# A change to a kernel

A Trainium2 kernel in raw Bass. Each change is traced through the code before it is run; then its result is given, and at the end why.

## The inputs

From the reference program:

~~~python
D_MODEL = 1024
BATCH = 1
SEQ = 2048
DEPTH = 1
GRID_W = 64
CTX_LEN = 256
M_HEADS = 4
M_HEAD_DIM = D_MODEL // M_HEADS
M_WIDTH = M_HEADS * M_HEAD_DIM
P_GROUPS = 4
P_WIDTH = D_MODEL // 2
P_GROUP_DIM = P_WIDTH // P_GROUPS
POOL_WINDOWS = (2, 4, 8, 16)
CHUNK = 128
N_DIR = 2
N_GATE_COLS = N_DIR * 2 * M_HEADS
N_BRANCH = 2
IN_SIZES = (M_WIDTH, M_WIDTH, M_WIDTH, M_WIDTH, M_WIDTH, N_GATE_COLS, P_WIDTH, P_WIDTH, N_BRANCH * D_MODEL)
IN_WIDTH = sum(IN_SIZES)
EPS = 1e-6
M_INIT = -1e30
kernel_name = 'hybrid_mlstm_pool_flow_block'
_drawn_inputs = setup_inputs
def setup_inputs(seed: int = 0) -> dict:
    key = jax.random.key(seed)
    ks = jax.random.split(key, 20)
    def nrm(k, shape, s):
        return jax.random.normal(k, shape, jnp.float32) * s
    i_b = nrm(ks[8], (DEPTH, N_DIR, 1, M_HEADS), 0.1)
    f_b = jnp.linspace(3.0, 6.0, M_HEADS, dtype=jnp.float32) + nrm(ks[9], (DEPTH, N_DIR, 1, M_HEADS), 0.1)
    return {
        'x': nrm(ks[0], (BATCH, SEQ, D_MODEL), 1.0),
        'c': nrm(ks[1], (BATCH, D_MODEL), 1.0),
        'ctx': nrm(ks[2], (BATCH, CTX_LEN, D_MODEL), 1.0),
        'c_ctx': nrm(ks[3], (D_MODEL,), 1.0),
        'norm_w': 1.0 + nrm(ks[4], (DEPTH, D_MODEL), 0.02),
        'ada_w': nrm(ks[5], (DEPTH, D_MODEL, 3 * D_MODEL), 0.5 * D_MODEL ** -0.5),
        'ada_b': nrm(ks[6], (DEPTH, 3 * D_MODEL), 0.01),
        'in_w': nrm(ks[7], (DEPTH, D_MODEL, IN_WIDTH), D_MODEL ** -0.5),
        'gate_b': jnp.concatenate([i_b, f_b], axis=2).reshape(DEPTH, N_GATE_COLS),
        'head_norm_w': 1.0 + nrm(ks[10], (DEPTH, M_WIDTH), 0.02),
        'pool_w': nrm(ks[11], (DEPTH, P_GROUPS, P_GROUP_DIM, P_GROUP_DIM), P_GROUP_DIM ** -0.5),
        'pool_scale': 1.0 + nrm(ks[12], (DEPTH, P_WIDTH), 0.1),
        'branch_m_w': nrm(ks[13], (DEPTH, M_WIDTH, D_MODEL), M_WIDTH ** -0.5),
        'branch_p_w': nrm(ks[14], (DEPTH, P_WIDTH, D_MODEL), P_WIDTH ** -0.5),
        'out_w': nrm(ks[15], (DEPTH, D_MODEL, D_MODEL), D_MODEL ** -0.5),
        'final_norm_w': 1.0 + nrm(ks[16], (D_MODEL,), 0.02),
    }
def setup_inputs(seed=0):
    import zlib
    import numpy as np
    out = dict(_drawn_inputs(seed))
    spreads = {}
    factors = {'ctx': 22.337,
     'c_ctx': 39.923,
     'norm_w': 8.0,
     'ada_b': 8.0,
     'head_norm_w': 64.0,
     'pool_scale': 5.643,
     'final_norm_w': 8.224}
    for name, (base, spread) in spreads.items():
        noise = np.random.default_rng([zlib.crc32(name.encode()), seed]).standard_normal(out[name].shape)
        drawn = base * np.exp(spread * noise) if base else spread * noise
        out[name] = __import__('jax').numpy.asarray(drawn.astype(out[name].dtype))
    for name, factor in factors.items():
        out[name] = (out[name] * factor).astype(out[name].dtype)
    return out
~~~

## The kernel

This version passes the check below. Parts that the changes do not touch are left out, as marked.

~~~python
import numpy as np
from contextlib import ExitStack
import concourse.bass as bass
from concourse import mybir
from concourse.alu_op_type import AluOpType as ALU
FP32 = mybir.dt.float32
FP32R = mybir.dt.float32r
ACT = mybir.ActivationFunctionType
P = 128
D = 1024
KT = D // P
SEQ, CTX = 2048, 256
# ... lines 13 to 18 left out
HD = D // HEADS
# ... lines 20 to 22 left out
EPS = 1e-6
# ... lines 24 to 26 left out
NGATE = 16
# ... lines 28 to 31 left out
TQ = 512
NTQ = SEQ // TQ
VW = HD + 2
# ... lines 35 to 37 left out
def hybrid_block(nc, x, c, ctx, c_ctx, norm_w, ada_w, ada_b, in_w, gate_b, head_norm_w, pool_w,
                 pool_scale, branch_m_w, branch_p_w, out_w, final_norm_w, out):
    x, ctx, out = x[0], ctx[0], out[0]
    def scratch(name, shape):
        return nc.dram_tensor(name, shape, FP32, kind="Internal").ap()
    gates_d = scratch("gates_d", (NGATE, TOK))
    qk_d = scratch("qk_d", (HEADS, 2, HB, P, NCH, 2, P))
    vk_d = scratch("vk_d", (NCH, HEADS, P, 3, HD))
    s_d = scratch("s_d", (HEADS, NX, P, P))
    ends_d = scratch("ends_d", (2, 2, HEADS * NCH))
    mprev_d = scratch("mprev_d", (2, HEADS * NCH))
    negm_d = scratch("negm_d", (2, NCH, HEADS, P))
    cols_d = scratch("cols_d", (P, 2, NCH, NQ, HEADS))
    u_d = scratch("u_d", (KT, P, SEQ))
    gm_d = scratch("gm_d", (KT, P, SEQ))
    gp_d = scratch("gp_d", (KT, P, SEQ))
    xe_d = scratch("xe_d", (2, P, KT, SEQ // 2))
    p_d = scratch("p_d", (PG, P, SEQ))
    zp_d = scratch("zp_d", (PG, P, SEQ))
# ... lines 57 to 62 stand in the diff
        def sem(name):
            return top.enter_context(nc.semaphore(name))
        def keep(name, shape, dt=FP32):
            return top.enter_context(nc.sbuf_tensor(name, shape, dt))
        ident = keep("ident", [P, P])
        vcol = keep("vcol", [P, 64])
        mgate = keep("mgate", [P, KT])
        bank = [top.enter_context(nc.psum_tensor(f"bank{n}", [P, TQ], FP32)) for n in range(2)]
# ... lines 71 to 74 left out
        bank += [top.enter_context(nc.psum_tensor(f"bank{n}", [P, TQ], FP32)) for n in range(6, 8)]
# ... lines 76 to 78 left out
        xlate = [late.enter_context(nc.sbuf_tensor(f"xlate{n}", [P, KT, HALF], FP32R, side="right")) for n in range(2)]
# ... lines 80 to 84 left out
        def xn(part, k, t0, w):
# ... lines 86 to 90 left out
        AS = 128
# ... lines 92 to 100 left out
        with ExitStack() as ph:
            def sb(name, shape, dt=FP32):
                return ph.enter_context(nc.sbuf_tensor(name, shape, dt))
# ... lines 104 to 106 left out
            XS, YS, GS = 9, 2, 8
# ... lines 108 to 128 left out
            x_loaded = [sem1(f"x_loaded{n}") for n in range(XS)]
# ... lines 130 to 152 left out
            def _(pool):
                nc.gpsimd.memset(ident[:, :], 0.0).then_inc(ident_made, 1)
# ... lines 155 to 167 left out
            def _(pe):
# ... lines 169 to 172 left out
                def modulation(n):
# ... lines 174 to 176 left out
                    for k in range(KT):
                        mm = pe.matmul(bank[6 + n % 2][0:2, 0:AS], sc[:, k, :], aw[:, n % WS1, k, :],
                                       start=(k == 0), stop=(k == KT - 1))
                    mm.then_inc(aw_used, 1)
                def turn_row(n):
                    pe.wait_ge(row_made, n + 1)
                    for t in range(TS):
                        f = n * TS + t
                        mm = pe.transpose(bank[1][:, 2 * f:2 * f + 2], mrow[:, n % 2, t * P:(t + 1) * P], ident[0:2, 0:2])
# ... lines 186 to 191 left out
                for g, (w, t0, kind, _) in enumerate(groups):
                    for j in range(KT):
# ... lines 194 to 197 left out
                        for r in range(w):
                            n = first[g] + r
                            mm = pe.matmul(bank[2 + m % 2][:, r * P:(r + 1) * P], xt[:, n % XS, j * P:(j + 1) * P],
# ... lines 201 to 243 left out
            def _(dve):
# ... lines 245 to 254 left out
                def scales(g):
# ... lines 256 to 270 left out
                    for n in range(a, b):
                        dve.tensor_scalar(diag[:, n % GS, :], ident[:, :], rstd[:, n:n + 1], None,
                                          ALU.mult).then_inc(diag_made, 1)
# ... lines 274 to 288 left out
                for a in range(2):
                    dve.tensor_tensor(modB[:, :, a], mod[:, 0:KT, a], vcol[:, VR["ada"]:VR["ada"] + KT],
                                      ALU.add)
                    last = dve.tensor_tensor(sc1[:, :, a], mod[:, KT:2 * KT, a],
                                             vcol[:, VR["ada"] + KT:VR["ada"] + 2 * KT], ALU.add)
                last.then_inc(mod_dve, 1)
                dve.wait_ge(mod_dve, 1)
                for a in range(2):
                    dve.scalar_tensor_tensor(out=modA[:, :, a], in0=sc1[:, :, a], scalar=1.0,
                                             in1=vcol[:, VR["norm"]:VR["norm"] + KT], op0=ALU.add,
                                             op1=ALU.mult).then_inc(mod_dve, 1)
# ... lines 300 to 316 left out
                dve.tensor_tensor(mgate[:, :], mod[:, 2 * KT:3 * KT, 0],
                                  vcol[:, VR["ada"] + 2 * KT:VR["ada"] + 3 * KT], ALU.add).then_inc(mod_dve, 1)
                dve.wait_ge(mod_dve, 4)
                dve.tensor_scalar(mgate[:, :], mgate[:, :], 0.5, None, ALU.mult).then_inc(mod_dve, 1)
# ... lines 321 to 324 left out
        wh = weights.enter_context(nc.sbuf_tensor("wh", [P, 2, KT, P], FP32R))
        wl = weights.enter_context(nc.sbuf_tensor("wl", [P, 2, KT, P], FP32R))
        wpair = wraw[:, :, :, :].rearrange("p a k f -> p (a k f)").rearrange("p (k f) -> p k f", k=KT)
        pair_loaded = sem("pair_loaded")
        HC = HEADS * NCH
        with ExitStack() as ph:
            def sb(name, shape, dt=FP32):
                return ph.enter_context(nc.sbuf_tensor(name, shape, dt))
# ... lines 333 to 362 left out
            gpieces = [(0, CTX)] + [(CTX + TQ * n, TQ) for n in range(NTQ)]
# ... lines 364 to 368 left out
            y_copied = sem("y_copied"); turned = sem("turned")
            turned_read = sem("turned_read"); v_hi = sem("v_hi")
# ... lines 371 to 377 stand in the diff
            PIECES = [(u, t, kind, t0, w) for u, (t, kind) in enumerate(UNITS)
                      for t0, w in ([cpiece] if kind in "kv" else []) + xpieces]
            NU, NPC = len(UNITS), len(PIECES)
# ... lines 381 to 387 left out
            assert NU % 2 == 0 and NPC % 4 == 0 and nqk[-1] % 2 == 0 and ntr[-1] % 2 == 0 and nk[-1] % 2 == 0
# ... lines 389 to 395 left out
            def _(sp):
                def scan_pair():
                    sp.wait_ge(w_hi, HEADS * NU + 2)
                    sp.wait_ge(w_lo, HEADS * NU + 2)
                    sp.dma_start(wpair, in_v[:, :, O0:O0 + 2 * P]).then_inc(pair_loaded, 16)
                def tile(i, u):
                    t, kind = UNITS[u % NU]
                    first_col, per_head = OFF[kind]
                    sp.wait_ge(w_hi, i * NU + (u + 1))
                    sp.wait_ge(w_lo, i * NU + (u + 1))
# ... lines 406 to 408 left out
                def store_turned(i, m):
# ... lines 410 to 415 left out
                    else:
                        for part in (1, 0):
                            sp.dma_start(vk_d[c0:c0 + cw, i, :, part, t * P:(t + 1) * P].rearrange("c p f -> p c f"),
                                         f32(vs[:, nv[m] % 2, 0:cw, part])).then_inc(v_stored[nv[m] % 2], 16)
# ... lines 420 to 449 left out
            def _(pool):
# ... lines 451 to 455 left out
                for d in range(2):
                    for k, dst in ((0, gi[d]), (1, gf[d])):
                        r = 2 * HEADS * d + HEADS * k
                        pool.dma_start(dst[:, :], gates_d[r:r + HEADS, :].rearrange("h (c t) -> (h c) t", t=P))\
# ... lines 460 to 481 left out
                for part in range(2):
# ... lines 483 to 489 stand in the diff
                pe.sem_inc(turned, 2)
                def turn(i, m):
# ... lines 492 to 498 left out
                    for b in range(w // P):
                        mm = pe.transpose(bank[4 + r % 2][:, b * P:(b + 1) * P],
                                          ymaj[:, r % 2, b * P:(b + 1) * P], ident[:, :])
                    mm.then_inc(turned, 1)
                def turn_rows():
                    pe.wait_ge(r_act, 8)
                    for d in range(2):
                        for q in range(NQ):
                            mm = pe.transpose(bank[6 + d][:, q * HC:(q + 1) * HC], gq[d][:, q, :], ident[0:HC, 0:HC])
                        mm.then_inc(q_turned, 1)
                pe.wait_ge(g_lo, 1)
                for n, (t0, w) in enumerate(gpieces):
                    if n >= 2:
                        pe.wait_ge(g_row, n - 1)
                    for k in range(KT):
                        for n3, (a, b) in enumerate(((wgh, 0), (wgh, 1), (wgl, 0))):
                            mm = pe.matmul(bank[6 + n % 2][0:NGATE, 0:w], a[:, k, :], xn(b, k, t0, w),
                                           start=(k == 0 and n3 == 0), stop=(k == KT - 1 and n3 == 2))
                    mm.then_inc(g_done, 1)
                def body(i, ahead):
                    for m, (u, t, kind, t0, w) in enumerate(PIECES):
                        if m == 0 or PIECES[m - 1][0] != u:
                            pe.wait_ge(w_hi, i * NU + (u + 1 + 2))
                            pe.wait_ge(w_lo, i * NU + (u + 1 + 2))
                        pe.wait_ge(piece_read, i * NPC + (m + 1))
                        for k in range(KT):
                            for n, (a, b) in enumerate(((wh, 0), (wh, 1), (wl, 0))):
                                mm = pe.matmul(bank[m % 4][:, 0:w], a[:, u % 2, k, :], xn(b, k, t0, w),
                                               start=(k == 0 and n == 0), stop=(k == KT - 1 and n == 2))
                        mm.then_inc(piece_done, 1)
# ... lines 529 to 534 left out
            def _(act):
                act.sem_inc(w_hi, 2)
                def turned_hi(i, m):
                    u, t, kind, t0, w = PIECES[m]
                    if kind == "v":
# ... lines 540 to 542 left out
                        act.activation(vs[:, a % 2, 0:cw, 0, :],
                                       bank[4 + r % 2][:, 0:w].rearrange("p (c t) -> p c t", t=P),
                                       ACT.Copy).then_inc(v_hi, 1)
                def split_hi(i, u):
                    if isinstance(i, int) and i == HEADS - 1 and u >= NU:
                        act.wait_ge(pair_loaded, 16)
                        act.wait_ge(piece_done, i * NPC + unit_end(u - 2))
                        act.activation(wh[:, u % 2], wpair[:, :, (u - NU) * P:(u - NU + 1) * P], ACT.Copy).then_inc(w_hi, 1)
                        return
                    act.wait_ge(w_loaded[u % 2], i * (16 * NU // 2) + 16 * (u // 2 + 1))
                    if u >= 2:
                        act.wait_ge(piece_done, i * NPC + unit_end(u - 2))
                    act.activation(wh[:, u % 2], wraw[:, u % 2], ACT.Copy).then_inc(w_hi, 1)
                def decay_logs():
# ... lines 557 to 560 left out
                    for d in range(2):
                        act.activation(gm[d][:, :], gt[d][:, :], ACT.Exp, scale=-1.0).then_inc(r_act, 1)
# ... lines 563 to 580 left out
                def body(i, ahead):
                    for m, (u, t, kind, t0, w) in enumerate(PIECES):
                        scale = HD ** -0.5 if kind == "k" else 1.0
                        if kind in "qk":
                            a, cw = nqk[m], w // P
                            act.wait_ge(piece_done, i * NPC + (NPC + m + 1))
                            if kind == "k":
                                act.wait_ge(turned, i * ntr[-1] + (ntr[m] + 1))
                                act.activation(ymaj[:, ntr[m] % 2, 0:w], bank[m % 4][:, 0:w], ACT.Copy,
                                               scale=scale).then_inc(y_copied, 1)
# ... lines 591 to 739 left out
        with ExitStack() as ph:
            def sb(name, shape, dt=FP32):
                return ph.enter_context(nc.sbuf_tensor(name, shape, dt))
# ... lines 743 to 746 left out
            NHALF = NL // 2
            QS, KS, VS, SS = 4, 3, 4, 4
# ... lines 749 to 799 left out
            XBANK, YBANK, SBANK = bank[4], bank[5], bank[6:8]
# ... lines 801 to 803 left out
            PIECES = [(trip, 2 * n + e, kind, e, tq) for trip in range(NTRIP)
# ... lines 805 to 844 left out
            def _(sp):
# ... lines 846 to 894 left out
                def store_h(l):
                    n, h, d = STEPS[l]
                    sp.wait_ge(fin, 5 * (l + 1))
                    dst = h_d if l < NHALF else hsum_d
# ... lines 899 to 958 left out
            def _(pe):
# ... lines 960 to 966 left out
                def score(l, n):
                    b, ka, qa = SCORES[n]
                    mm = pe.matmul(SBANK[l % 2][:, 0:P], k_t[:, l % KS, b, ka, :], q_t[:, l % QS, b, qa, :],
# ... lines 970 to 972 left out
                def update(s, L, V, ubank):
                    pe.wait_ge(ek_hi, s + 1)
                    pe.wait_ge(ek_lo, s + 1)
                    for b in range(HB):
                        for n, (e_, va) in enumerate(((ek_h, 0), (ek_h, 1), (ek_l, 0))):
                            mm = pe.matmul(ubank[:, b, 0:VW], e_[:, L, b * P:(b + 1) * P],
# ... lines 979 to 1000 left out
                def piece_matmul(x):
# ... lines 1002 to 1013 left out
                    a, part = ((wh, 0), (wh, 1), (wl, 0))[n]
                    mm = pe.matmul(bank[m % 2][:, :], a[:, u % 2, k, :], xlate[part][:, k, tq * TQ:(tq + 1) * TQ],
# ... lines 1016 to 1246 left out
            def _(pool):
# ... lines 1248 to 1263 left out
                def inverse_counts(axis, length, w):
                    cnt = [min(n + w - w // 2, length) - max(n - w // 2, 0) for n in range(length)]
                    link(pool.memset(icnt[:, axis, 0:length], 1.0 / w))
                    for n in range(length):
                        if cnt[n] != w:
                            last = pool.memset(icnt[:, axis, n:n + 1], 1.0 / cnt[n])
# ... lines 1270 to 1274 left out
                def row_sums(src, dst, w):
                    step = 1
                    while step < w:
# ... lines 1278 to 1283 left out
                        src, dst, step = dst, src, 2 * step
                    return src, dst
                def col_sums(src, dst, w):
                    step, nr = 1, GRID_H // PARTS
                    while step < w:
# ... lines 1289 to 1294 left out
                        src, dst, step = dst, src, 2 * step
# ... lines 1296 to 1333 left out
        with ExitStack() as ph:
            def sb(name, shape, dt=FP32):
                return ph.enter_context(nc.sbuf_tensor(name, shape, dt))
# ... lines 1337 to 1342 left out
            hw_row = sb("hw_row", [P, D])
            fn_row = sb("fn_row", [P, D])
            hsum = sb("hsum", [P, QT, D])
# ... lines 1346 to 1356 left out
            gmt = sb("gmt", [P, 2, TQ])
            gpt = sb("gpt", [P, 2, TQ])
# ... lines 1359 to 1365 stand in the diff
            hss = sb("hss", [P, 4, 2, HEADS])
# ... lines 1367 to 1373 stand in the diff
            h_dve = sem("h_dve"); h_act = sem("h_act"); h_turned = sem("h_turned"); y_made = sem("y_made5")
            y_hi = sem("y_hi"); y_lo = sem("y_lo")
            mix_loaded = [sem(f"mix_loaded{n}") for n in range(2)]
            mix_hi = sem("mix_hi"); mix_lo = sem("mix_lo"); mix_done = sem("mix_done")
            yp_made = sem("yp_made"); yp_hi = sem("yp_hi"); yp_lo = sem("yp_lo")
# ... lines 1379 to 1386 stand in the diff
            M0, T_O = KT // 2, KT // 2 + KT
            W_PAST, PAIRS_PAST = W_BEFORE + NT, 16 * (NT // 2)
            SRC = {"m": branch_m_w[0].rearrange("(j p) n -> p j n", p=P),
# ... lines 1390 to 1395 stand in the diff
            def weight(T):
                s = T % 3
                return (wh[:, s], wl[:, s]) if s < 2 else (wh_c[:, :, :], wl_c[:, :, :])
# ... lines 1399 to 1407 left out
            def _(sp):
                def tile(T):
                    i, t = T // NT5, T % NT5
# ... lines 1411 to 1415 left out
                    else:
                        m, n = ("m", t - M0) if t < T_O else ("o", t - T_O)
# ... lines 1418 to 1442 left out
                def residual_x(i, q):
                    if i:
                        sp.wait_ge(o_stored[q], 16 * i)
                    sp.dma_start(xo[:, q, :], x[i * TQ + q * P:i * TQ + (q + 1) * P, :]).then_inc(x_loaded, 16)
                def store(i, q):
                    sp.wait_ge(o_ready, i * QT + q + 1)
                    sp.dma_start(out[i * TQ + q * P:i * TQ + (q + 1) * P, :], xo[:, q, :]).then_inc(o_stored[q], 16)
                sp.dma_start(pw[:, :, :], pool_w[0].rearrange("g c n -> c g n")).then_inc(rows_loaded[0], 16)
# ... lines 1451 to 1453 left out
                sp.dma_start(hw_row[:, :], head_norm_w[0].partition_broadcast(P)).then_inc(rows_loaded[1], 16)
# ... lines 1455 to 1462 left out
                tile(3)
# ... lines 1464 to 1469 stand in the diff
                        if T + 4 < NTQ * NT5:
# ... lines 1471 to 1479 left out
                        elif t < T_O:
# ... lines 1481 to 1487 left out
                            if i + 1 < NTQ and n >= KT - 2:
                                pooled(i + 1, n - (KT - 2))
                        elif i + 1 < NTQ:
                            n = t - T_O
# ... lines 1492 to 1505 left out
                for q in range(QT):
                    sp.wait_ge(o_stored[q], 16 * NTQ)
            @block.tensor
            def _(pe):
                def turn_hidden(i, q):
# ... lines 1511 to 1514 left out
                    for j in range(KT):
                        mm = pe.transpose(bank[4 + j // 4][:, (j % 4) * P:(j % 4 + 1) * P],
                                          hsum[:, q, j * P:(j + 1) * P], ident[:, :])
                    mm.then_inc(h_turned, 1)
                def group(i, g):
# ... lines 1520 to 1526 left out
                    for n, (a, b) in enumerate(((pw_h, mix_h), (pw_h, mix_l), (pw_l, mix_h))):
                        mm = pe.matmul(bank[2 + g % 2][:, :], a[:, g, :], b[:, g % 2, :], start=(n == 0), stop=(n == 2))
                    mm.then_inc(mix_done, 1)
                def products(dst, w, b, col, kt, ready):
                    for k in range(kt):
                        ready(k)
                        for r, (a, c) in enumerate(((0, 0), (0, 1), (1, 0))):
                            mm = pe.matmul(dst[:, :], w[a][:, k, col:col + P], b[c][:, k, :],
                                           start=(k == 0 and r == 0), stop=(k == kt - 1 and r == 2))
                    mm.then_inc(unit_done, 1)
# ... lines 1537 to 1539 left out
                def pooled_unit(i, n):
                    T = i * NT5 + n // 2
# ... lines 1542 to 1547 left out
                    def ready(k):
                        if n == 0:
                            pe.wait_ge(yp_hi, i * PG + k + 1)
                            pe.wait_ge(yp_lo, i * PG + k + 1)
                    w = [as_pair(a) for a in weight(T)]
                    products(bank[2 + n % 2], w, (yp_h, yp_l), n % 2 * P, PG, ready)
                def hidden_unit(i, n):
                    weights_ready(i * NT5 + M0 + n)
# ... lines 1556 to 1562 stand in the diff
                            pe.wait_ge(y_lo, (i + 1) * QT)
                    products(bank[n % 2], weight(i * NT5 + M0 + n), (y_h, y_l), 0, KT, ready)
# ... lines 1565 to 1593 stand in the diff
                            turn_hidden(i, TURN_P[n // 2])
                    for n in range(KT):
                        hidden_unit(i, n)
                    for n in range(KT):
                        if i + 1 < NTQ and n in GROUP:
                            group(i + 1, GROUP[n])
# ... lines 1600 to 1608 stand in the diff
                    act.wait_ge(w_loaded[T % 2], LOADS_BEFORE + 16 * (T // 2 + 1))
                    if T >= 3:
                        act.wait_ge(unit_done, last_unit(T - 3))
                    act.activation(weight(T)[0], wraw[:, T % 2], ACT.Copy).then_inc(w_hi, 1)
                def squares(i, q):
# ... lines 1614 to 1621 left out
                    act.activation(hss[:, 2, q % 2], hss[:, 1, q % 2], ACT.Sqrt).then_inc(h_act, 1)
                def hidden_hi(i, q):
                    act.wait_ge(y_made, i * QT + q + 1)
                    if i:
                        act.wait_ge(unit_done, (i - 1) * NU + 2 * KT)
                    act.activation(y_h[:, :, q * P:(q + 1) * P], yt[:, :, :], ACT.Copy).then_inc(y_hi, 1)
                def pooled_hi(i, g):
# ... lines 1629 to 1632 left out
                    act.activation(mix_h[:, g % 2], mixt[:, g % 2], ACT.Copy).then_inc(mix_hi, 1)
                def branch_hi(i, g):
                    act.wait_ge(yp_made, i * PG + g + 1)
                    if i:
                        act.wait_ge(unit_done, (i - 1) * NU + KT)
                    act.activation(yp_h[:, g], ypt[:, :], ACT.Copy).then_inc(yp_hi, 1)
                def merged_hi(i, n):
                    act.wait_ge(m_made, i * KT + n + 1)
# ... lines 1641 to 1654 stand in the diff
                    s = (slice(0, D - P), slice(D - P, D))[part]
                    act.activation(junk_o[:, s], xo[:, q, s], ACT.Square,
                                   accum_out=oss[:, 0, part * QT + q:part * QT + q + 1]).then_inc(o_act, 1)
# ... lines 1658 to 1663 stand in the diff
                pooled_hi(0, 1)
                branch_hi(0, 0)
# ... lines 1666 to 1669 left out
                squares(0, 0)
                branch_hi(0, 3)
# ... lines 1672 to 1679 stand in the diff
                            if i == 0:
                                if t + 1 < QT:
                                    squares(0, t + 1)
                                hidden_hi(0, t)
                            else:
                                if t == 0:
                                    hidden_hi(i, 1)
                                    for q in range(QT):
                                        out_square(i - 1, 0, q)
                                if t == 1:
                                    for q in range(QT):
                                        out_square(i - 1, 1, q)
                                if t == 2:
                                    out_root(i - 1)
                                if t in TURN_P:
                                    hidden_hi(i, TURN_P[t])
                        elif t < T_O:
# ... lines 1697 to 1704 stand in the diff
                                if n in GROUP:
                                    branch_hi(i + 1, GROUP[n])
                                if n in NORM:
                                    squares(i + 1, NORM[n])
                                if n - 1 in TURN_O:
                                    hidden_hi(i + 1, TURN_O[n - 1])
# ... lines 1711 to 1720 stand in the diff
                    dve.wait_ge(w_hi, W_PAST + T + 1)
                    h, l = weight(T)
                    dve.tensor_tensor(l, wraw[:, T % 2], f32(h), ALU.subtract).then_inc(w_lo, 1)
                def norms(i, q):
                    t, L = i * QT + q, q % 2
                    dve.wait_ge(h_act, t * (HEADS + 1) + HEADS)
                    dve.tensor_scalar(hss[:, 1, L], hss[:, 0, L], 1.0 / HD, EPS, ALU.mult, ALU.add).then_inc(h_dve, 1)
                    dve.wait_ge(h_act, t * (HEADS + 1) + HEADS + 1)
                    dve.reciprocal(hss[:, 3, L], hss[:, 2, L]).then_inc(h_dve, 1)
                    dve.wait_ge(h_dve, t * HSTEP + 2)
                    for h in range(HEADS):
                        s = slice(h * HD, (h + 1) * HD)
                        dve.scalar_tensor_tensor(out=hsum[:, q, s], in0=hsum[:, q, s], scalar=hss[:, 3, L, h:h + 1],
                                                 in1=hw_row[:, s], op0=ALU.mult, op1=ALU.mult).then_inc(h_dve, 1)
                def gate_hidden(i, q):
# ... lines 1736 to 1741 left out
                    for b in range(2):
                        half = dve.tensor_tensor(yt[:, 4 * b:4 * b + 4], bank[4 + b][:, :].rearrange("p (j t) -> p j t", t=P),
                                                 ut[:, q % 2, 4 * b:4 * b + 4], ALU.mult)
                    half.then_inc(y_made, 1)
                def branch(i, g):
# ... lines 1747 to 1751 left out
                    dve.scalar_tensor_tensor(out=ypt[:, :], in0=bank[2 + g % 2][:, :],
                                             scalar=vcol[:, VR["pool"] + g:VR["pool"] + g + 1], in1=zpt[:, g % 2],
                                             op0=ALU.mult, op1=ALU.mult).then_inc(yp_made, 1)
                def gate_pooled(i, n):
                    dve.wait_ge(unit_done, i * NU + n + 1)
# ... lines 1757 to 1759 left out
                    dve.scalar_tensor_tensor(out=mp_[:, n], in0=gpt[:, n % 2], scalar=1.0, in1=bank[2 + n % 2][:, :],
                                             op0=ALU.add, op1=ALU.mult).then_inc(p_gated, 1)
                def merge(i, n):
                    c = i * KT + n
                    dve.wait_ge(unit_done, i * NU + KT + n + 1)
# ... lines 1765 to 1768 left out
                    dve.scalar_tensor_tensor(out=mm_[:, :], in0=gmt[:, n % 2], scalar=1.0, in1=bank[n % 2][:, :],
                                             op0=ALU.add, op1=ALU.mult).then_inc(m_gated, 1)
                    dve.wait_ge(m_gated, c + 1)
                    dve.wait_ge(p_gated, c + 1)
                    dve.tensor_tensor(mm_[:, :], mm_[:, :], mp_[:, n], ALU.add).then_inc(m_made, 1)
                def merged_lo(i, n):
                    c = i * KT + n
                    dve.wait_ge(m_hi, c + 1)
# ... lines 1777 to 1788 stand in the diff
                    dve.tensor_tensor(oss[:, 3, 0:QT], oss[:, 0, 0:QT], oss[:, 0, QT:2 * QT], ALU.add).then_inc(o_dve, 1)
                    dve.wait_ge(o_dve, i * 3 + 1)
                    dve.tensor_scalar(oss[:, 1, 0:QT], oss[:, 3, 0:QT], 1.0 / D, EPS, ALU.mult, ALU.add).then_inc(o_dve, 1)
                    dve.wait_ge(o_act, a + 2 * QT + 1)
                    dve.reciprocal(oss[:, 3, QT:2 * QT], oss[:, 2, 0:QT]).then_inc(o_dve, 1)
                    dve.wait_ge(o_dve, i * 3 + 3)
                def out_norm(i, q):
                    dve.scalar_tensor_tensor(out=xo[:, q], in0=xo[:, q], scalar=oss[:, 3, QT + q:QT + q + 1], in1=fn_row[:, :],
                                             op0=ALU.mult, op1=ALU.mult).then_inc(o_ready, 1)
# ... lines 1798 to 1802 left out
                dve.wait_ge(rows_loaded[1], 16)
                dve.tensor_scalar(hw_row[:, :], hw_row[:, :], 0.25, None, ALU.mult).then_inc(rows_ready, 1)
                branch(0, 3)
                dve.wait_ge(rows_ready, 1)
                norms(0, 0)
# ... lines 1808 to 1815 stand in the diff
                            if i == 0:
                                gate_pooled(0, 2 * t)
# ... lines 1818 to 1821 left out
                            else:
                                if t == 0:
                                    residual(i - 1, KT - 1)
                                    gate_hidden(i, 1)
                                if t == 2:
                                    out_stats(i - 1)
# ... lines 1828 to 1833 left out
                        elif t < T_O:
                            n = t - M0
                            if i and n < 2:
# ... lines 1837 to 1848 stand in the diff
                                if n in NORM:
                                    norms(i + 1, NORM[n])
# ... lines 1851 to 1860 stand in the diff
                def hidden_lo(i, q):
                    pool.wait_ge(y_hi, i * QT + q + 1)
# ... lines 1863 to 1880 left out
                for i in range(1, NTQ):
# ... lines 1882 to 1911 left out
~~~

## The check

Each version is built for the chip and then run in the instruction-level simulator with its race detector on. The run must end, and the outputs must be finite and agree with the reference within bounds. A version can fail by a data race, a semaphore race, a deadlock, NaN or inf, wrong values, a read of memory that it has not written, or a refusal by the build. The simulator fills memory that was never written with NaN and refuses most reads of bytes that still belong to an earlier tile.

## Change 1, to the kernel above

~~~diff
--- before.py
+++ after.py
@@ -57,6 +57,7 @@
     mix_d = scratch("mix_d", (PG, P, SEQ))
     h_d = scratch("h_d", (NX, P, D))
     hsum_d = scratch("hsum_d", (NX, P, D))
+    gate_d = scratch("gate_d", (KT, P))
     in_v = in_w[0].rearrange("(j p) n -> p j n", p=P)
     ada_v = ada_w[0].rearrange("(j p) n -> p j n", p=P)
     with ExitStack() as top:
@@ -371,7 +372,7 @@
             kt_stored = [sem(f"kt_stored{n}") for n in range(2)]
             v_stored = [sem(f"v_stored{n}") for n in range(2)]
             pz_stored = [sem(f"pz_stored{n}") for n in range(2)]
-            tz_made = sem("tz_made"); xe_stored = sem("xe_stored")
+            tz_made = sem("tz_made"); xe_stored = sem("xe_stored"); gate_stored = sem("gate_stored")
             UNITS = [(t, kind) for t in range(HB) for kind in "qkv"] + [(0, "p"), (0, "s")]
             OFF = {"q": (Q0, HD), "k": (K0, HD), "v": (V0, HD), "p": (POOL0, P), "s": (ZP0, P)}
             cpiece, xpieces = (0, CTX), [(CTX + TQ * n, TQ) for n in range(NTQ)]
@@ -483,7 +484,10 @@
                     pool.dma_start(xe_d[part], f32(xearly[part][:, :, CTX:CTX + HALF])).then_inc(xe_stored, 16)
                 pool.wait_ge(negm_st, 16 * 2 * HEADS)
                 pool.wait_ge(cols_st, 32)
+                pool.dma_start(gate_d.rearrange("j p -> p j"), mgate[:, :],
+                               allow_slow_non_contiguous=True).then_inc(gate_stored, 16)
                 pool.wait_ge(xe_stored, 32)
+                pool.wait_ge(gate_stored, 16)
             @block.tensor
             def _(pe):
                 pe.sem_inc(piece_done, NPC)
@@ -1359,7 +1363,8 @@
             mm_ = sb("merged_m", [P, TQ])
             m_h = sb("m_h", [P, KT, TQ], FP32R)
             m_l = sb("m_l", [P, KT, TQ], FP32R)
-            of = sb("of", [P, 2, TQ])
+            og = sb("og", [P, QT, P])
+            gate_row = sb("gate_row", [P, D])
             xo = sb("xo", [P, QT, D])
             junk_h = sb("junk_h", [P, HD], mybir.dt.bfloat16)
             junk_o = sb("junk_o", [P, D], mybir.dt.bfloat16)
@@ -1367,7 +1372,7 @@
             oss = sb("oss", [P, 4, 2 * QT])
             mp_ = hsum[:, :, :].rearrange("p q f -> p (q f)").rearrange("p (n t) -> p n t", t=TQ)
             unit_done = sem("unit_done")
-            rows_loaded = [sem(f"rows_loaded{n}") for n in range(3)]; rows_ready = sem("rows_ready")
+            rows_loaded = [sem(f"rows_loaded{n}") for n in range(4)]; rows_ready = sem("rows_ready")
             pw_hi = sem("pw_hi"); pw_lo = sem("pw_lo")
             h_loaded = [sem(f"h_loaded{n}") for n in range(QT)]
             u_loaded = [sem(f"u_loaded{n}") for n in range(2)]
@@ -1379,8 +1384,8 @@
             gm_loaded = [sem(f"gm_loaded{n}") for n in range(2)]
             gp_loaded = [sem(f"gp_loaded{n}") for n in range(2)]
             p_gated = sem("p_gated"); m_gated = sem("m_gated"); m_made = sem("m_made"); m_hi = sem("m_hi"); m_lo = sem("m_lo")
-            of_made = sem("of_made"); o_turned = sem("o_turned"); x_loaded = sem("x5_loaded")
-            x_added = sem("x_added"); o_act = sem("o_act"); o_dve = sem("o_dve"); o_ready = sem("o_ready")
+            o_read = sem("o_read"); tail_done = sem("tail_done"); x_loaded = sem("x5_loaded")
+            x_added = sem("x_added"); o_act = sem("o_act"); tail_act = sem("tail_act"); o_dve = sem("o_dve"); o_ready = sem("o_ready")
             o_stored = [sem(f"o_stored{n}") for n in range(QT)]
             UNITS = [(m, n) for m in "pmo" for n in range(KT)]
             NU, NT5 = len(UNITS), KT // 2 + 2 * KT
@@ -1390,6 +1395,8 @@
                    "p": branch_p_w[0].rearrange("(j p) n -> p j n", p=P),
                    "o": out_w[0].rearrange("(j p) n -> p j n", p=P)}
             HSTEP = 2 + HEADS
+            FIRST = [bank[0], bank[6], bank[7], bank[0]]
+            LAST = [bank[1], bank[6], bank[7], bank[2]]
             def last_unit(T):
                 i, t = T // NT5, T % NT5
                 return i * NU + (2 * t + 2 if t < M0 else t + KT // 2 + 1)
@@ -1464,6 +1471,7 @@
                 hidden(0, 3)
                 hidden_gate(0, 1)
                 sp.dma_start(fn_row[:, :], final_norm_w.partition_broadcast(P)).then_inc(rows_loaded[2], 16)
+                sp.dma_start(gate_row[:, :], gate_d.rearrange("j p -> (j p)").partition_broadcast(P)).then_inc(rows_loaded[3], 16)
                 for i in range(NTQ):
                     for t in range(NT5):
                         T = i * NT5 + t
@@ -1556,7 +1564,7 @@
                     if n >= 2:
                         pe.wait_ge(m_gated, i * KT + n - 1)
                     elif i:
-                        pe.wait_ge(of_made, (i - 1) * KT + KT - 1 + n)
+                        pe.wait_ge(o_read, (i - 1) * KT + KT - 1 + n)
                     def ready(k):
                         if n == 0 and k == 0:
                             pe.wait_ge(y_hi, (i + 1) * QT)
@@ -1565,29 +1573,38 @@
                 def output_unit(i, n):
                     weights_ready(i * NT5 + T_O + n)
                     if n >= 2:
-                        pe.wait_ge(of_made, i * KT + n - 1)
+                        pe.wait_ge(o_read, i * KT + n - 1)
                     else:
                         pe.wait_ge(m_gated, i * KT + KT - 1 + n)
-                    def ready(k):
-                        if n == 0:
+                    w = weight(i * NT5 + T_O + n)
+                    def part(dst, k, q):
+                        at = slice(q * P, (q + 1) * P)
+                        for r, (a, c) in enumerate(((m_h, 0), (m_h, 1), (m_l, 0))):
+                            mm = pe.matmul(dst[:, at], a[:, k, at], w[c][:, k, :],
+                                           start=(k == 0 and r == 0), stop=(k == KT - 1 and r == 2))
+                        return mm
+                    last = (i, n) == (NTQ - 1, KT - 1)
+                    rest, dst = range(QT), LAST if last else [bank[n % 2]] * QT
+                    if n == 0:
+                        for k in range(KT):
                             pe.wait_ge(m_hi, i * KT + k + 1)
                             pe.wait_ge(m_lo, i * KT + k + 1)
-                    products(bank[n % 2], weight(i * NT5 + T_O + n), (m_h, m_l), 0, KT, ready)
-                def turn_output(i, n):
-                    pe.wait_ge(of_made, i * KT + n + 1)
-                    if i * KT + n >= 2:
-                        pe.wait_ge(x_added, i * KT + n - 1)
-                    for q in range(QT):
-                        mm = pe.transpose(bank[6 + n % 2][:, q * P:(q + 1) * P], of[:, n % 2, q * P:(q + 1) * P], ident[:, :])
-                    mm.then_inc(o_turned, 1)
+                            for q in range(QT - 1):
+                                part(FIRST[q], k, q)
+                        rest = range(QT - 1, QT)
+                    for q in rest:
+                        for k in range(KT):
+                            mm = part(dst[q], k, q)
+                        if last:
+                            mm.then_inc(tail_done, 1)
+                    if not last:
+                        mm.then_inc(unit_done, 1)
                 pe.wait_ge(pw_lo, 1)
                 for g in range(PG):
                     group(0, g)
                 for i in range(NTQ):
                     for n in range(KT):
                         pooled_unit(i, n)
-                        if i and n == 0:
-                            turn_output(i - 1, KT - 1)
                         if i == 0 and n % 2 == 1:
                             turn_hidden(0, n // 2)
                         elif i and n % 2 == 1 and n // 2 in TURN_P:
@@ -1600,9 +1617,6 @@
                         if i + 1 < NTQ and n in TURN_O:
                             turn_hidden(i + 1, TURN_O[n])
                         output_unit(i, n)
-                        if n >= 1:
-                            turn_output(i, n - 1)
-                turn_output(NTQ - 1, KT - 1)
             @block.scalar
             def _(act):
                 def split_hi(T):
@@ -1641,14 +1655,9 @@
                     if i and n == 0:
                         act.wait_ge(unit_done, i * NU)
                     act.activation(m_h[:, n], mm_[:, :], ACT.Copy).then_inc(m_hi, 1)
-                def output(i, n):
-                    act.wait_ge(unit_done, i * NU + 2 * KT + n + 1)
-                    if i * KT + n >= 2:
-                        act.wait_ge(o_turned, i * KT + n - 1)
-                    act.activation(of[:, n % 2], bank[n % 2][:, :], ACT.Copy,
-                                   scale=mgate[:, n:n + 1]).then_inc(of_made, 1)
                 def out_square(i, part, q):
-                    act.wait_ge(x_added, i * KT + (KT - 1, KT)[part])
+                    tail = q if part and i == NTQ - 1 else 0
+                    act.wait_ge(x_added, i * KT + (KT - 1, KT)[part] + tail)
                     c = i * (2 * QT + 1) + part * QT + q
                     if c:
                         act.wait_ge(o_act, c)
@@ -1658,6 +1667,9 @@
                 def out_root(i):
                     act.wait_ge(o_dve, i * 3 + 2)
                     act.activation(oss[:, 2, 0:QT], oss[:, 1, 0:QT], ACT.Sqrt).then_inc(o_act, 1)
+                def tail_root(q):
+                    act.wait_ge(o_dve, (NTQ - 1) * 3 + 3 * q + 2)
+                    act.activation(oss[:, 2, q:q + 1], oss[:, 1, q:q + 1], ACT.Sqrt).then_inc(tail_act, 1)
                 act.wait_ge(rows_loaded[0], 16)
                 act.activation(pw_h[:, :, :], pw[:, :, :], ACT.Copy).then_inc(pw_hi, 1)
                 pooled_hi(0, 0)
@@ -1672,8 +1684,6 @@
                 for i in range(NTQ):
                     for t in range(NT5):
                         T = i * NT5 + t
-                        if i and t == 0:
-                            output(i - 1, KT - 1)
                         if T + 2 < NTQ * NT5:
                             split_hi(T + 2)
                         if t < M0:
@@ -1697,8 +1707,6 @@
                             merged_hi(i, t - M0)
                         else:
                             n = t - T_O
-                            if n >= 1:
-                                output(i, n - 1)
                             if i + 1 < NTQ:
                                 if n in SPLIT:
                                     pooled_hi(i + 1, SPLIT[n])
@@ -1711,10 +1719,11 @@
                 i = NTQ - 1
                 for q in range(QT):
                     out_square(i, 0, q)
-                output(i, KT - 1)
+                out_square(i, 1, 0)
                 for q in range(QT):
-                    out_square(i, 1, q)
-                out_root(i)
+                    if q + 1 < QT:
+                        out_square(i, 1, q + 1)
+                    tail_root(q)
             @block.vector
             def _(dve):
                 def split_lo(T):
@@ -1777,12 +1786,41 @@
                     dve.wait_ge(m_made, c + 1)
                     dve.tensor_tensor(m_l[:, n], mm_[:, :], f32(m_h[:, n]), ALU.subtract).then_inc(m_lo, 1)
                 def residual(i, n):
-                    dve.wait_ge(o_turned, i * KT + n + 1)
+                    c = i * KT + n
+                    dve.wait_ge(unit_done, i * NU + 2 * KT + n + 1)
+                    s = slice(n * P, (n + 1) * P)
+                    if c:
+                        dve.wait_ge(x_added, c)
+                    if n == 0:
+                        for q in range(QT):
+                            read = dve.tensor_tensor(og[:, q, :], FIRST[q][:, q * P:(q + 1) * P], gate_row[:, s], ALU.mult)
+                        read.then_inc(o_read, 1)
+                    else:
+                        dve.tensor_tensor(og[:, :, :], bank[n % 2][:, :].rearrange("p (q f) -> p q f", f=P),
+                                          gate_row[:, s].unsqueeze(1).broadcast_to([P, QT, P]), ALU.mult).then_inc(o_read, 1)
                     if n == 0:
                         dve.wait_ge(x_loaded, 16 * QT * (i + 1))
-                    s = slice(n * P, (n + 1) * P)
-                    dve.tensor_tensor(xo[:, :, s], bank[6 + n % 2][:, :].rearrange("p (q f) -> p q f", f=P),
-                                      xo[:, :, s], ALU.add).then_inc(x_added, 1)
+                    dve.wait_ge(o_read, c + 1)
+                    dve.tensor_tensor(xo[:, :, s], og[:, :, :], xo[:, :, s], ALU.add).then_inc(x_added, 1)
+                def tail_residual(q):
+                    c, s = NTQ * KT - 1 + q, slice(D - P, D)
+                    dve.wait_ge(tail_done, q + 1)
+                    if q == 0:
+                        dve.wait_ge(x_added, c)
+                    dve.tensor_tensor(og[:, q, :], LAST[q][:, q * P:(q + 1) * P], gate_row[:, s],
+                                      ALU.mult).then_inc(o_read, 1)
+                    dve.wait_ge(o_read, c + 1)
+                    dve.tensor_tensor(xo[:, q, s], og[:, q, :], xo[:, q, s], ALU.add).then_inc(x_added, 1)
+                def tail_stats(q):
+                    c = (NTQ - 1) * 3 + 3 * q
+                    dve.wait_ge(o_act, (NTQ - 1) * (2 * QT + 1) + QT + q + 1)
+                    dve.tensor_tensor(oss[:, 3, q:q + 1], oss[:, 0, q:q + 1], oss[:, 0, QT + q:QT + q + 1],
+                                      ALU.add).then_inc(o_dve, 1)
+                    dve.wait_ge(o_dve, c + 1)
+                    dve.tensor_scalar(oss[:, 1, q:q + 1], oss[:, 3, q:q + 1], 1.0 / D, EPS, ALU.mult, ALU.add).then_inc(o_dve, 1)
+                    dve.wait_ge(tail_act, q + 1)
+                    dve.reciprocal(oss[:, 3, QT + q:QT + q + 1], oss[:, 2, q:q + 1]).then_inc(o_dve, 1)
+                    dve.wait_ge(o_dve, c + 3)
                 def out_stats(i):
                     a = i * (2 * QT + 1)
                     dve.wait_ge(o_act, a + 2 * QT)
@@ -1808,8 +1846,6 @@
                 for i in range(NTQ):
                     for t in range(NT5):
                         T = i * NT5 + t
-                        if i and t == 0:
-                            residual(i - 1, KT - 2)
                         if T + 2 < NTQ * NT5:
                             split_lo(T + 2)
                         if t < M0:
@@ -1837,12 +1873,13 @@
                                 out_norm(i - 1, n + 2)
                             if i == 0 and n == 0:
                                 dve.wait_ge(rows_loaded[2], 16)
+                                dve.wait_ge(rows_loaded[3], 16)
                             merge(i, n)
                             merged_lo(i, n)
                         else:
                             n = t - T_O
-                            if n >= 2:
-                                residual(i, n - 2)
+                            if n >= 1:
+                                residual(i, n - 1)
                             if i + 1 < NTQ:
                                 if n in GROUP:
                                     branch(i + 1, GROUP[n])
@@ -1851,10 +1888,11 @@
                                 if n - 1 in TURN_O:
                                     gate_hidden(i + 1, TURN_O[n - 1])
                 i = NTQ - 1
-                residual(i, KT - 2)
-                residual(i, KT - 1)
-                out_stats(i)
+                tail_residual(0)
                 for q in range(QT):
+                    if q + 1 < QT:
+                        tail_residual(q + 1)
+                    tail_stats(q)
                     out_norm(i, q)
             @block.gpsimd
             def _(pool):
~~~

### Trace

1. The hunks in order.
 - DRAM scratch `gate_d` (8,128) is added.
 - Semaphore `gate_stored` is added in phase 2.
 - The pool queue stores `mgate` to `gate_d` and waits 16.
 - Buffer `of` [P,2,512] goes. `og` [P,4,128] and `gate_row` [P,1024] come.
 - `rows_loaded` grows to 4. `of_made` and `o_turned` go. `o_read`, `tail_done` and `tail_act` come.
 - `FIRST` and `LAST` bank lists are added. SP loads `gate_row`.
 - `hidden_unit` waits on `o_read`.
 - `output_unit` makes token-major products. `turn_output` is removed.
 - ACT loses `output` and gains a per-q tail. DVE gets a new `residual`, `tail_residual` and `tail_stats`, and the residual calls shift from n-2 to n-1.

2. The gate row. DVE writes `mgate` in phase 1 and finishes with the 0.5 scaling. The pool DMA is in a later phase's block, and the `with ExitStack() as ph` phases separate the two; the block boundary lines are left out. The store puts mgate[p,j] at gate_d[j,p], so flat index j*128+p is feature j*128+p. SP then broadcasts "(j p)" to 128 partitions, and `gate_row[:, n*P:(n+1)*P]` is the gate for unit n. The pool waits `gate_stored` 16 before leaving phase 2, so the DRAM bytes exist before phase 5. The destination has 4-byte runs, 1024 descriptors in all, which is slow but far below any count limit. DVE waits `rows_loaded[3]` at i=0, n=0 of the merges, ahead of residual(0,0). The values are right and ordered.

3. Space. `of` was 4096 bytes per partition; `og` is 2048 and `gate_row` 4096, so growth is 2048. The total cannot be formed from the printed lines. Phase 5 has a net gain of two semaphores and phase 2 of one.

4. Matmul orientation. `pe.matmul(dst[:, at], a[:, k, at], w[c][:, k, :])` gives lhsT.T @ rhs: tokens on partitions, 128 features on the free axis. The terms are m_h·w_h, m_h·w_l and m_l·w_h, the same three products as before. The old path computed features by tokens, scaled per feature and transposed. The new result needs no transpose, and the gate becomes a free-axis multiply. The arithmetic agrees.

5. Do the accumulation groups clear one another? For n=0, q=0,1,2 are interleaved over k in bank 0, 6 and 7, one open group per bank. q=3 starts in bank 0 after q=0 has had k=7. The Trainium skill's PSUM page says that a first matmul clears bits over the bank and not data, so the finished q=0 columns stay. For n≥1 the four groups run one after another, each closed before the next start; in all but the last unit (i=3, n=7) they run in one bank. No open sum is cut.

6. Are the banks free? Unit n=0 waits `m_gated` i*8+7, which frees bank 0 after merge n=6. Unit 1 waits i*8+8, which frees bank 1. Unit 2 waits `o_read` i*8+1, given by residual(i,0) after its last read of bank 0, 6 or 7. Unit 7 at i=1 waits 14, given by residual(1,5), which read bank 1. `hidden_unit(1,0)` waits 7 (residual(0,6), bank 0) and `hidden_unit(1,1)` waits 8 (residual(0,7), bank 1). With the transposes gone, the printed phase 5 lines use banks 6 and 7 only through `FIRST` and `LAST`.

7. The last unit, i=3, n=7. It waits `o_read` 30, given by residual(3,5), so bank 1 is free. Banks 6 and 7 were read by residual(3,0). Bank 2 was last read by gate_pooled(3,6); merges wait `p_gated` up to 32 on DVE, before those residuals. DVE meanwhile reads bank 0 for residual(3,6). In the tail DVE reads LAST[q] while PE writes LAST[q+1]: banks 1, 6, 7 and 2 are all distinct. No same-bank pair arises.

8. Who misses the `unit_done` that unit (3,7) does not give? The largest split wait is T=79: last_unit(76) = 72+21 = 93, and unit (3,6) brings 95. merged_hi(3,0) needs 72. DVE reaches only residual(3,6), which needs 72+16+7 = 95. The tail uses `tail_done`. Nothing visible needs 96.

9. DVE order and deadlock. At output step n, DVE runs split_lo(T+2), then residual(i,n-1). The split needs ACT's split_hi, which waits for unit n-1. Unit n-1 needs residual(i,n-3), issued two steps earlier. PE runs group and turn for step n before output n, and DVE's branch follows residual(i,n-1), whose unit precedes that group on PE. At t=0 of the next i, residual(i-1,7) comes before gate_hidden(i,1), and its unit is already required by the split. No cycle.

10. residual(i,0) now comes at n=1, one step earlier, and waits `x_loaded` 64*(i+1). Could SP issue that load too late? SP's output branch is `elif i + 1 < NTQ`, so x for i=3 cannot be issued there; the exact call is left out. SP at step T prefetches T+4, and DVE has already split T+2 before the residual, so SP can pass that step without the residual. The question closes on the visible structure.

11. Counts of `residual`. c=0: `o_read` 1, add, `x_added` 1. c=12: waits `x_added` 12, `o_read` 13, then `x_added` 13. c=30: 31 and 31. The `og` reuse is guarded by `x_added` c, and the read after write by `o_read` c+1. Each multiply has one PSUM input and one SBUF input, which VectorE may take.

12. Tail counts. tail_residual(0): c=31, waits `x_added` 31, `o_read` 32, `x_added` 32; q=3 gives 35. out_square(3,1,q) waits 24+8+q = 32+q. `o_act` starts at 27; part 0 gives 31, and part 1 gives 32+q, exactly what tail_stats waits. `o_dve` runs 10, 11, 12 for q=0; tail_root waits 11, the reciprocal waits `tail_act` 1, and then the wait is 12. For q=3, c=18 and the last value is 21. ACT's out_square(3,1,q+1) needs tail_residual(q+1), which DVE issues before tail_stats(q), so neither blocks.

13. Same-engine hazards in the tail. out_norm(3,q) reads xo columns written by tail_residual(q); the `o_act` wait orders them through ACT's wait on `x_added`. The scalar it reads follows the wait on c+3. ACT writes oss[:,0,QT+q+1] while DVE reads index QT+q: separate bytes. For i≤2, out_square keeps tail 0 and waits i*8+7 or i*8+8. All increments on each new compute semaphore come from one engine in order.

14. The riskiest new access is the last unit's write of banks 1, 6, 7 and 2 beside DVE reads. It is closed by `pe.wait_ge(o_read, i * KT + n - 1)` and by one bank per q with `tail_done`. What remains is the 2 KiB of growth and the unseen allocation lines. The forecast is a pass.

Verdict before the run: it passes the check (chance of passing: 86 in 100).

### Result

The version passed the check. It also gave the right result on a Trainium2 chip.

## Why change 1 passed

A near version failed with a data race:

~~~text
PsumBankConflict: PSUM bank conflict (core 0): DVE READ(bank1) and the earlier PE WRITE(bank1) both use PSUM bank 1, partitions 0-31, and nothing orders them: the earlier instruction is PE instruction #14055 and engine DVE is only synchronized with PE instructions through #14035.
Prior Instruction I-27835 :  PE Matmult out=[dt.float32@bank1_set+128:[[512, 128], [1, 128]]] in=[dt.float32r@wl_set+1792:[[2048, 128], [1, 128]], dt.float32r@m_h_set+3200:[[4096, 128], [1, 128]]] start_tensor_calc=False stop_tensor_calc=False tile_size=(128, 128) tile_position=(0, 0) 
[cut]
~~~

From that version to this one:

~~~diff
--- before.py
+++ after.py
@@ -1397,4 +1397,5 @@
             HSTEP = 2 + HEADS
             FIRST = [bank[0], bank[6], bank[7], bank[0]]
+            LAST = [bank[1], bank[6], bank[7], bank[2]]
             def last_unit(T):
                 i, t = T // NT5, T % NT5
@@ -1583,5 +1584,6 @@
                                            start=(k == 0 and r == 0), stop=(k == KT - 1 and r == 2))
                         return mm
-                    rest = range(QT)
+                    last = (i, n) == (NTQ - 1, KT - 1)
+                    rest, dst = range(QT), LAST if last else [bank[n % 2]] * QT
                     if n == 0:
                         for k in range(KT):
@@ -1593,8 +1595,8 @@
                     for q in rest:
                         for k in range(KT):
-                            mm = part(bank[n % 2], k, q)
-                        if (i, n) == (NTQ - 1, KT - 1):
+                            mm = part(dst[q], k, q)
+                        if last:
                             mm.then_inc(tail_done, 1)
-                    if (i, n) != (NTQ - 1, KT - 1):
+                    if not last:
                         mm.then_inc(unit_done, 1)
                 pe.wait_ge(pw_lo, 1)
@@ -1806,5 +1808,5 @@
                     if q == 0:
                         dve.wait_ge(x_added, c)
-                    dve.tensor_tensor(og[:, q, :], bank[(KT - 1) % 2][:, q * P:(q + 1) * P], gate_row[:, s],
+                    dve.tensor_tensor(og[:, q, :], LAST[q][:, q * P:(q + 1) * P], gate_row[:, s],
                                       ALU.mult).then_inc(o_read, 1)
                     dve.wait_ge(o_read, c + 1)
~~~

The easiest place to break is the last output unit (3,7), the only one whose pieces DVE reads before the whole unit is done. PE adds `tail_done` after each `q` and goes straight on to the next, so DVE reads piece q while PE writes piece q+1.

In the near version every piece stood in `bank[(KT - 1) % 2]`, bank 1. The message fits: the PE write at `bank1_set+128` with `m_h_set+3200` (6·512+128) is q=1, k=6. The DVE read is likely that of q=0, released by `tail_done` 1, which covers no matmul of q=1. Disjoint columns do not help: the Trainium skill's PSUM page and the message both count by bank and 32-partition quadrant.

Here `LAST = [bank[1], bank[6], bank[7], bank[2]]` gives each piece its own bank, and `dst[q]` and `LAST[q]` keep writer and reader on the same one. The banks are free by then. The unit waits `o_read` 30, which DVE gives in residual(3,5). That comes after residual(3,0) read banks 6 and 7, and after gate_pooled(3,6) read bank 2. The concurrent residual(3,6) reads bank 0.

Every other unit sends `unit_done` only after all four pieces, and the next unit writes other banks. Sharing one bank among the pieces is safe there for n≥1, where the groups run one after another.

The trace in hindsight. The forecast was right. Step 7 decided it, naming the PE and DVE overlap and the distinct banks 1, 6, 7 and 2; step 14 named the same risk as the greatest. The tail counts recount correctly: `o_read` 32 to 35, `o_act` 32+q, `o_dve` up to 21. Step 10 rested on left-out SP lines for the time of the x load, and step 3 on an allocation total that cannot be formed. The pass settles both for the build and simulator, and the separate chip run gave the right result. Step 2 also relied on left-out block boundary lines.

To carry over. When a consumer is changed to read a PSUM result piece by piece while the matmuls of the next piece run, check that consecutive pieces lie in different banks, or in different 32-partition quadrants of one bank, and that each bank's previous reader is covered by a wait; disjoint columns of one bank and quadrant are not enough.
